# A change to a kernel

A Trainium2 kernel in raw Bass. Each change is traced through the code before it is run; then its result is given, and at the end why.

## The inputs

From the reference program:

~~~python
D_MODEL = 1024
BATCH = 1
SEQ = 256
DEPTH = 1
N_HEADS = 8
HEAD_DIM = 64
ATTN_WIDTH = N_HEADS * HEAD_DIM
CONV_WIDTH = D_MODEL // 2
CONV_KERNEL = 31
MOBA_BLOCK = 256
MOBA_TOPK = 3
Q_CHUNK = 64
D_FF = 4 * D_MODEL
EPS = 1e-6
IN_COLS = 3 * ATTN_WIDTH + 2 * CONV_WIDTH + 2 * D_MODEL
kernel_name = "hybrid_moba_conformer_conv_block"
_drawn_inputs = setup_inputs
def setup_inputs(seed: int = 0) -> dict:
    key = jax.random.key(seed)
    ks = jax.random.split(key, 20)
    n = jax.random.normal
    f = jnp.float32
    return {
        "x": n(ks[0], (BATCH, SEQ, D_MODEL), f),
        "g_mix": 1.0 + 0.02 * n(ks[1], (DEPTH, D_MODEL), f),
        "w_in": n(ks[2], (DEPTH, D_MODEL, IN_COLS), f) * D_MODEL ** -0.5,
        "b_glu": 0.02 * n(ks[3], (DEPTH, 2 * CONV_WIDTH), f),
        "w_dw": n(ks[4], (DEPTH, CONV_KERNEL, CONV_WIDTH), f) * CONV_KERNEL ** -0.5,
        "b_dw": 0.02 * n(ks[5], (DEPTH, CONV_WIDTH), f),
        "ln_g": 1.0 + 0.02 * n(ks[6], (DEPTH, CONV_WIDTH), f),
        "ln_b": 0.02 * n(ks[7], (DEPTH, CONV_WIDTH), f),
        "w_conv_pw": n(ks[8], (DEPTH, CONV_WIDTH, D_MODEL), f) * CONV_WIDTH ** -0.5,
        "b_conv_pw": 0.02 * n(ks[9], (DEPTH, D_MODEL), f),
        "w_attn_up": n(ks[10], (DEPTH, ATTN_WIDTH, D_MODEL), f) * ATTN_WIDTH ** -0.5,
        "w_out": n(ks[11], (DEPTH, D_MODEL, D_MODEL), f) * D_MODEL ** -0.5,
        "g_ffn": 1.0 + 0.02 * n(ks[12], (DEPTH, D_MODEL), f),
        "w_ff1": n(ks[13], (DEPTH, D_MODEL, D_FF), f) * D_MODEL ** -0.5,
        "w_ff2": n(ks[14], (DEPTH, D_FF, D_MODEL), f) * D_FF ** -0.5,
        "g_final": 1.0 + 0.02 * n(ks[15], (D_MODEL,), f),
    }
def setup_inputs(seed=0):
    import zlib
    import numpy as np
    out = dict(_drawn_inputs(seed))
    spreads = {}
    factors = {'g_mix': 6.01,
     'b_glu': 8.0,
     'b_dw': 12.966,
     'ln_g': 26.14,
     'ln_b': 26.5,
     'b_conv_pw': 18.977,
     'g_ffn': 8.832,
     'g_final': 8.102}
    for name, (base, spread) in spreads.items():
        noise = np.random.default_rng([zlib.crc32(name.encode()), seed]).standard_normal(out[name].shape)
        drawn = base * np.exp(spread * noise) if base else spread * noise
        out[name] = __import__('jax').numpy.asarray(drawn.astype(out[name].dtype))
    for name, factor in factors.items():
        out[name] = (out[name] * factor).astype(out[name].dtype)
    return out
~~~

## The kernel

This version passes the check below. Parts that the changes do not touch are left out, as marked.

~~~python
from contextlib import ExitStack
import concourse.bass as bass
from concourse import mybir
P = 128
T = 256
TT = T // P
D = 1024
KD = D // P
HEADS, HD = 8, 64
A = HEADS * HD
C = D // 2
CC = C // P
TAPS = 31
F = 4 * D
W = 512
HK = 4
EPS = 1e-6
SCALE = HD ** -0.5
MASKED = -1e30
SLOTS = 4
WARM = 9
AHEAD = 3
AHEAD_LOOP = 2
ORDER = [3, 4, 0, 1, 2, 5, 6, 7, 8]
UG, Q, K, V, GA, GC = 1, 2, 3, 4, 5, 7
U_ATTN = 2 * len(ORDER)
U_CONV = U_ATTN + 2
U_OUT = U_CONV + 2
U_FF = U_OUT + 4
FB = F // W
U_LOOP = U_FF + 2
U_LAST = U_LOOP + 4 * (FB - 1)
UNITS = U_LAST + 2
assert U_LOOP % SLOTS == 0
S_VEC = 1
GLU_AT = {2: 0, 4: 1}
S_QT, S_KT = 6, 8
S_ATT = 9
PAIRS = HEADS // 2
S_OT = S_ATT + 6
S_BIAS = 13
S_LN = 16
S_SILU = U_ATTN
CONV = [(tap, c) for tap in range(10) for c in (0, 1)]
CONV += [(tap, c) for tap in range(10) for c in (2, 3)]
CONV += [(tap, c) for tap in range(10, TAPS) for c in range(4)]
CONV_AT = {2: 6, 3: 14, 4: 9, 5: 9, 6: 9, 7: 9, 8: 9, 9: 10, 10: 10, 11: 10, 12: 10, 13: 10, 14: 9}
assert len(CONV) == sum(CONV_AT.values()) == TAPS * 4
F32 = mybir.dt.float32
F32R = mybir.dt.float32r
BF16 = mybir.dt.bfloat16
ALU = mybir.AluOpType
ACT = mybir.ActivationFunctionType
AX = mybir.AxisListType
V_BGLU, V_BDW, V_LNG, V_LNB, V_GFFN = 0, 8, 12, 16, 20
VROWS = 28
def conv_share(step):
    first = sum(CONV_AT[m] for m in CONV_AT if m < step)
    return range(first, first + CONV_AT.get(step, 0))
def conv_before(m):
    tap, c = CONV[m]
    return CONV.index((tap - 1, c))
def build(nc, x, g_mix, w_in, b_glu, w_dw, b_dw, ln_g, ln_b, w_conv_pw, b_conv_pw,
          w_attn_up, w_out, g_ffn, w_ff1, w_ff2, g_final, out):
    x_v = x.rearrange("b (t p) d -> p (b t) d", p=P)
    out_v = out.rearrange("b (t p) d -> p (b t) d", p=P)
    win_v = w_in.rearrange("l (c p) n -> p (l c) n", p=P)
    wattn_v = w_attn_up.rearrange("l (c p) n -> p (l c) n", p=P)
# ... lines 69 to 72 left out
    def unit_source(n):
# ... lines 74 to 84 left out
        return wff1_v[:, HK * (n - U_FF):HK * (n - U_FF) + HK, 0:W]
    def glu_source(n, part):
        b, half = divmod(n, 2)
        col = (ORDER[0] + part) * W + b * W // 2
        return win_v[:, HK * half:HK * half + HK, col:col + W // 2]
    with ExitStack() as ctx:
        def sb(name, shape, dt=F32):
            return ctx.enter_context(nc.sbuf_tensor(name, shape, dt))
        def sem(name):
            return ctx.enter_context(nc.semaphore(name))
# ... lines 95 to 99 left out
        b_hi = sb("b_hi", [P, KD, T], F32R)
        b_lo = sb("b_lo", [P, KD, T], F32R)
        res = sb("res", [P, TT, D])
        nat = sb("nat", [P, TT, D])
        gates = sb("gates", [P, 2, TT, D])
        v_nat = sb("v_nat", [P, TT, A])
        qk_t = sb("qk_t", [P, 2, CC, T])
        probs = sb("probs", [P, 768])
        probs_t = sb("probs_t", [P, 768])
        o_nat = sb("o_nat", [P, TT, A])
        PAD = TAPS - 1
        z = sb("z", [P, CC, PAD + T])
        conv = sb("conv", [P, CC, T])
        zn = sb("zn", [P, TT, C])
        gmix = sb("gmix", [P, KD])
        vec = sb("vec", [P, VROWS])
        dw = sb("dw", [P, TAPS * CC])
# ... lines 117 to 120 left out
        ident_b = sb("ident_b", [P, P], BF16)
        mask_b = sb("mask_b", [P, T], BF16)
# ... lines 123 to 130 left out
        mean_var = sb("mean_var", [P, TT, 2])
        ln_var = sb("ln_var", [P, TT])
        smax = sb("smax", [P, PAIRS, 4])
        nbias = sb("nbias", [P, PAIRS, 4])
        psums = sb("psums", [P, PAIRS, 4])
        rinv = sb("rinv", [P, PAIRS, 4])
        gmix_rows = o_nat[0:KD, 0, 2 * P:3 * P]
        vec_rows = o_nat[0:VROWS, 0, 0:P]
        dw_rows = o_nat[0:TAPS * CC, 1, 0:P]
        bias_raw = gfin_bc
        hid = nat[:, 0, :].rearrange("p (c t) -> p c t", c=4)
        hid_sq = nat[:, 1, :].rearrange("p (c t) -> p c t", c=4)
        silu_x = zn[:, :, :].rearrange("p t c -> p (t c)").rearrange("p (c t) -> p c t", c=CC)
        ps = ctx.enter_context(nc.psum_tensor("ps", [P, 8, W], F32))
        TB, SB0 = 4, 6
        def x_chunk(k):
            bank = (4, 5, 2, 3)[k // 2]
            return ps[:, bank, k % 2 * T:k % 2 * T + T]
        def tile_chunks(bank, t):
            return ps[:, bank + t, :].rearrange("p (c t) -> p c t", c=4)
        def chunks(bank):
            return ps[:, bank:bank + 2, :].rearrange("p b n -> p (b n)").rearrange("p (c t) -> p c t", c=4)
        raw_full = [sem(f"raw_full{i}") for i in range(SLOTS)]
        x_full = [sem(f"x_full{t}") for t in range(TT)]
        first_full = sem("first_full")
        first_hi = sem("first_hi")
        first_lo = sem("first_lo")
# ... lines 158 to 162 left out
        vec_full = sem("vec_full")
# ... lines 164 to 167 left out
        const_made = sem("const_made")
        ident_made = sem("ident_made")
        vec_tr = sem("vec_tr")
        vec_made = sem("vec_made")
# ... lines 172 to 175 left out
        ms_made = sem("ms_made")
        rstd_made = sem("rstd_made")
        evac = sem("evac")
        glu_tr = sem("glu_tr")
        glu_sig = sem("glu_sig")
        z_made = sem("z_made")
        conv_step = sem("conv_step")
        conv_tr = sem("conv_tr")
        ln_chain = sem("ln_chain")
        zn_made = sem("zn_made")
        zn_tr = sem("zn_tr")
        silu_sig = sem("silu_sig")
        silu_lin = sem("silu_lin")
# ... lines 189 to 195 left out
        nbias_made = sem("nbias_made")
        exp_made = sem("exp_made")
        p_tr = sem("p_tr")
        pt_made = sem("pt_made")
        pv_done = sem("pv_done")
        rinv_made = sem("rinv_made")
        o_made = sem("o_made")
        o_tr = sem("o_tr")
        o_hi = sem("o_hi")
        o_lo = sem("o_lo")
        bias_zero = sem("bias_zero")
        bias_full = sem("bias_full")
        bias_hi = sem("bias_hi")
        bias_split = sem("bias_split")
# ... lines 210 to 233 left out
        def raw_count(n):
            return 16 * (n // SLOTS + 2)
        @block.sync
        def _(sp):
            def load(n, source):
                if n >= SLOTS:
                    sp.wait_ge(lo_made, n - SLOTS + 1)
                sp.dma_start(raw[:, n % SLOTS], source).then_inc(raw_full[n % SLOTS], 16)
            def load_halves(n, rows, full):
                for part in range(2):
                    sp.dma_start(raw[:, n, rows, part * W // 2:(part + 1) * W // 2],
                                 glu_source(n, part)[:, rows]).then_inc(full, 16)
            for t in range(TT):
                sp.dma_start(res[:, t], x_v[:, t]).then_inc(x_full[t], 16)
            load_halves(0, slice(0, 2), first_full)
            load_halves(0, slice(2, HK), raw_full[0])
            for n in range(1, U_LOOP):
                if n // 2 <= UG:
                    load_halves(n, slice(0, HK), raw_full[n])
                else:
                    load(n, unit_source(n))
                if n == 1:
                    for row, v in ((V_BGLU, b_glu), (V_BDW, b_dw), (V_LNG, ln_g), (V_LNB, ln_b), (V_GFFN, g_ffn)):
                        rows = v.shape[1] // P
                        sp.dma_start(o_nat[row:row + rows, 0, 0:P], v.rearrange("l (c p) -> (l c) p", p=P)).then_inc(vec_full, 16)
                    sp.dma_start(dw_rows, w_dw.rearrange("l j (c p) -> (l j c) p", p=P)).then_inc(vec_full, 16)
                if n == 8:
                    sp.wait_ge(bias_zero, 1)
                    for row in (0, 32):
                        sp.dma_start(bias_raw[row:row + 1, :], b_conv_pw[:, :]).then_inc(bias_full, 16)
                if n == 22:
                    sp.wait_ge(bias_hi, 1)
                    sp.wait_ge(bias_split, 1)
                    sp.dma_start(gfin_bc[:], g_final.rearrange("(a d) -> a d", a=1).to_broadcast([P, D])).then_inc(bc_full, 16)
            with sp.Fori(0, FB - 1) as i:
                for j in range(4):
                    if j < 2:
                        source = wff1_v[:, HK * j:HK * j + HK, bass.ds(i * W + W, W)]
                    else:
                        source = wff2_v[bass.ds(i, 1), :, :, (j - 2) * W:(j - 1) * W].rearrange("f p c n -> p (f c) n")
                    sp.wait_ge(lo_made, i * 4 + (U_LOOP + j - SLOTS + 1))
                    sp.dma_start(raw[:, j], source).then_inc(raw_full[j], 16)
            for j in range(2):
                load(U_LAST + j, wff2_v[FB - 1, :, :, j * W:j * W + W])
            for t in range(TT):
                sp.wait_ge(out_made, t + 1)
                sp.dma_start(out_v[:, t, 0:W], res[:, t, 0:W]).then_inc(stored, 16)
            sp.wait_ge(stored, 32 * TT)
        @block.gpsimd
# ... lines 283 to 298 left out
            def inverse_root(k, source, count):
                pool.wait_ge(ms_made, count)
                n = source.shape[1]
                nc.gpsimd.tensor_tensor(rstd[:, k, 0:n], source, half_neg[:, 0:n], ALU.pow).then_inc(rstd_made, 1)
# ... lines 303 to 311 left out
        def _(act):
            act.dma_start(gmix_rows, g_mix.rearrange("l (c p) -> (l c) p", p=P)).then_inc(gmix_full, 16)
            def high(n):
                act.wait_ge(raw_full[n % SLOTS], raw_count(n))
                if n >= SLOTS:
                    act.wait_ge(used, n - SLOTS + 1)
                part = slice(0, HK) if n else slice(2, HK)
                nc.scalar.copy(w_hi[:, n % SLOTS, part], raw[:, n % SLOTS, part]).then_inc(hi_made, 1)
# ... lines 320 to 334 left out
            def take(b):
                bank = 2 * (b % 2)
                act.wait_ge(used, 2 * b + 2)
                if b == 0:
                    act.wait_ge(rstd_made, 1)
                if b == Q:
                    act.wait_ge(glu_tr, CC)
                if b < 2 or b in (Q, K):
                    dst, fn = nat[:, :, (b % 2) * W:(b % 2) * W + W], ACT.Copy
                elif b == V:
                    dst, fn = v_nat[:], ACT.Copy
                else:
                    g, col = divmod(b - GA, 2)
                    dst, fn = gates[:, g, :, col * W:col * W + W], ACT.Sigmoid
                for t in range(TT):
                    last = nc.scalar.activation(dst[:, t], ps[:, bank + t], fn, scale=rstd[:, 0, t:t + 1])
                last.then_inc(evac, 1)
            def qk_out(i, bank):
                act.wait_ge(qk_tr, i + 1)
                nc.scalar.copy(qk_t[:, i], chunks(bank)).then_inc(qk_made, 1)
            def exps(p):
                act.wait_ge(nbias_made, p + 1)
                for h in range(2):
                    nc.scalar.activation(probs[:, 256 * h:256 * h + 256], ps[:, SB0 + h, 0:256], ACT.Exp,
                                         bias=nbias[:, p, h:h + 1], scale=SCALE, accum_out=psums[:, p, h:h + 1])
                for h in range(2):
                    last = nc.scalar.activation(probs[:, 512 + 128 * h:640 + 128 * h], ps[:, SB0 + h, 256:384],
                                                ACT.Exp, bias=nbias[:, p, 2 + h:3 + h], scale=SCALE,
                                                accum_out=psums[:, p, 2 + h:3 + h])
                last.then_inc(exp_made, 1)
            def probs_out(p):
                act.wait_ge(p_tr, p + 1)
                if p:
                    act.wait_ge(pv_done, p)
                nc.scalar.copy(probs_t[:], ps[:, TB:TB + 2, :].rearrange("p b n -> p (b n)")[:, 0:768]).then_inc(pt_made, 1)
            for n in range(U_LOOP):
                if n + AHEAD < U_LOOP + AHEAD_LOOP:
                    high(n + AHEAD)
                if n == S_VEC:
                    act.wait_ge(vec_tr, 1)
                    nc.scalar.copy(vec[:], ps[:, SB0 + 1, 0:VROWS]).then_inc(vec_made, 1)
                    nc.scalar.copy(dw[:], ps[:, SB0 + 1, P:P + TAPS * CC]).then_inc(vec_made, 1)
                if n in GLU_AT:
                    act.wait_ge(vec_made, 1)
                    for c in (2 * GLU_AT[n], 2 * GLU_AT[n] + 1):
                        act.wait_ge(glu_tr, c + 1)
                        nc.scalar.activation(conv[:, c], ps[:, TB + c, T:2 * T], ACT.Sigmoid,
                                             bias=vec[:, V_BGLU + CC + c:V_BGLU + CC + c + 1]).then_inc(glu_sig, 1)
                if n == S_QT:
                    qk_out(0, TB)
                if n == S_KT:
                    qk_out(1, SB0)
                if n == S_BIAS:
                    act.wait_ge(bias_full, 32)
                    nc.scalar.copy(bias_rows[:], bias_raw[:]).then_inc(bias_hi, 1)
                if n < U_ATTN and n % 2 == 1 and n // 2 < GA:
                    take(n // 2)
                if S_ATT + 1 <= n <= S_ATT + PAIRS:
                    probs_out(n - S_ATT - 1)
                if S_ATT <= n < S_ATT + PAIRS:
                    exps(n - S_ATT)
                if n == S_ATT + PAIRS - 1:
                    take(GA)
                if n < U_ATTN and n % 2 == 1 and n // 2 > GA:
                    take(n // 2)
                if n == S_OT:
                    act.wait_ge(o_tr, 1)
                    nc.scalar.copy(b_hi[:, 0:CC], chunks(TB)).then_inc(o_hi, 1)
                if n == S_SILU:
                    for c in range(CC):
                        act.wait_ge(zn_tr, 1)
                        nc.scalar.activation(conv[:, c], chunks(SB0)[:, c], ACT.Sigmoid, bias=vec[:, V_LNB + c:V_LNB + c + 1],
                                             scale=vec[:, V_LNG + c:V_LNG + c + 1]).then_inc(silu_sig, 1)
                    for half in range(2):
                        act.wait_ge(silu_made, half + 1)
                        pair = slice(2 * half, 2 * half + 2)
                        nc.scalar.copy(b_hi[:, CC + 2 * half:CC + 2 * half + 2], silu_x[:, pair]).then_inc(cz_hi, 1)
                if n in (U_CONV + 1, U_OUT):
                    col, bank = n - U_CONV - 1, (TB, SB0)[n - U_CONV - 1]
                    for t in range(TT):
                        act.wait_ge(m_tr, 2 * col + t + 1)
                        nc.scalar.copy(a_hi[:, 4 * col:4 * col + 4, t * P:t * P + P], tile_chunks(bank, t)).then_inc(m_hi, 1)
                if n in (U_OUT + 3, U_FF):
                    half = 0 if n == U_OUT + 3 else 1
                    act.wait_ge(h_tr, half + 1)
                    for c in range(4):
                        k = 4 * half + c
                        nc.scalar.activation(b_hi[:, k], chunks(2 - 2 * half)[:, c], ACT.Copy,
                                             scale=vec[:, V_GFFN + k:V_GFFN + k + 1]).then_inc(h_hi, 1)
                if n == U_FF:
                    for t in range(TT):
                        nc.scalar.activation(nat[:, t], res[:, t], ACT.Square,
                                             accum_out=sq_sum[:, 1, t:t + 1]).then_inc(sq_made, 1)
            def relu_out(blocks, units):
                for half in range(2):
                    if half == 0:
                        act.wait_ge(ff1_half, blocks)
                    else:
                        act.wait_ge(used, units)
                    pair = slice(2 * half, 2 * half + 2)
                    nc.scalar.activation(hid[:, pair], ps[:, TB + 2 * half:TB + 2 * half + 2, 0:T],
                                         ACT.Relu).then_inc(relu_made, 1)
            def hidden_high(dst, blocks):
                act.wait_ge(square_made, blocks)
                nc.scalar.copy(dst[:, 0:4], hid_sq).then_inc(f_hi, 1)
# ... lines 440 to 466 left out
        def _(dve):
            def low(n):
                dve.wait_ge(hi_made, n + 1)
                nc.vector.tensor_tensor(w_lo[:, n % SLOTS], raw[:, n % SLOTS], w_hi[:, n % SLOTS].bitcast(F32),
                                        ALU.subtract).then_inc(lo_made, 1)
# ... lines 472 to 475 left out
            for pair in range(4):
                dve.wait_ge(xt_hi, 2 * pair + 2)
                for k in (2 * pair, 2 * pair + 1):
                    nc.vector.scalar_tensor_tensor(out=a_lo[:, k], in0=x_chunk(k), scalar=gmix[:, k:k + 1],
                                                   in1=a_hi[:, k].bitcast(F32), op0=ALU.mult,
                                                   op1=ALU.subtract).then_inc(xt_lo, 1)
                if pair == 0:
                    dve.wait_ge(first_hi, 1)
                    nc.vector.tensor_tensor(w_lo[:, 0, 0:2], raw[:, 0, 0:2], w_hi[:, 0, 0:2].bitcast(F32),
                                            ALU.subtract).then_inc(first_lo, 1)
                if pair == 1:
                    dve.wait_ge(hi_made, 1)
                    nc.vector.tensor_tensor(w_lo[:, 0, 2:HK], raw[:, 0, 2:HK], w_hi[:, 0, 2:HK].bitcast(F32),
                                            ALU.subtract).then_inc(lo_made, 1)
            low(1)
            low(2)
            dve.wait_ge(sq_made, TT)
            nc.vector.tensor_scalar(ms[:, 0], sq_sum[:, 0, 0:TT], 1.0 / D, EPS, ALU.mult, ALU.add).then_inc(ms_made, 1)
            def conv_products(step):
                for m in conv_share(step):
                    tap, c = CONV[m]
                    if tap == 0:
                        nc.vector.tensor_scalar(conv[:, c], z[:, c, 0:T], dw[:, c:c + 1], vec[:, V_BDW + c:V_BDW + c + 1],
                                                ALU.mult, ALU.add).then_inc(conv_step, 1)
                    else:
                        dve.wait_ge(conv_step, conv_before(m) + 1)
                        w = tap * CC + c
                        nc.vector.scalar_tensor_tensor(out=conv[:, c], in0=z[:, c, tap:tap + T], scalar=dw[:, w:w + 1],
                                                       in1=conv[:, c], op0=ALU.mult, op1=ALU.add).then_inc(conv_step, 1)
            def row_max(p):
                dve.wait_ge(scored, p + 1)
                nc.vector.tensor_reduce(smax[:, p, 0:2], ps[:, SB0:SB0 + 2, 0:256], AX.X,
                                        ALU.max).then_inc(max_made, 1)
                nc.vector.tensor_reduce(smax[:, p, 2:4], ps[:, SB0:SB0 + 2, 256:384], AX.X,
                                        ALU.max).then_inc(max_made, 1)
                dve.wait_ge(max_made, 2 * p + 2)
                nc.vector.tensor_scalar(nbias[:, p], smax[:, p], -SCALE, None, ALU.mult).then_inc(nbias_made, 1)
            def inverse(p):
                dve.wait_ge(exp_made, p + 1)
                nc.vector.reciprocal(rinv[:, p], psums[:, p]).then_inc(rinv_made, 1)
            def o_out(p):
                dve.wait_ge(pv_done, p + 1)
                dve.wait_ge(rinv_made, p + 1)
                for s in range(2):
                    last = nc.vector.tensor_tensor(
                        o_nat[:, 1 - s, 128 * p:128 * p + 128].rearrange("p (h d) -> p h d", h=2),
                        ps[:, SB0:SB0 + 2, 384 + HD * s:384 + HD * s + HD],
                        rinv[:, p, 2 * s:2 * s + 2].rearrange("p (h a) -> p h a", a=1).to_broadcast([P, 2, HD]), ALU.mult)
                last.then_inc(o_made, 1)
            def tile_products(n, t):
                if t == 0:
                    dve.wait_ge(tile_done, n - U_CONV + 1)
                else:
                    dve.wait_ge(used, n + 1)
            for n in range(U_LOOP):
                if n in GLU_AT:
                    dve.wait_ge(vec_made, 2)
                    for c in (2 * GLU_AT[n], 2 * GLU_AT[n] + 1):
                        dve.wait_ge(glu_sig, c + 1)
                        nc.vector.scalar_tensor_tensor(out=z[:, c, PAD:PAD + T], in0=ps[:, TB + c, 0:T],
                                                       scalar=vec[:, V_BGLU + c:V_BGLU + c + 1], in1=conv[:, c],
                                                       op0=ALU.add, op1=ALU.mult).then_inc(z_made, 1)
                    dve.wait_ge(z_made, 2 * GLU_AT[n] + 2)
                    dve.wait_ge(const_made, 4)
                if S_ATT + 2 <= n < S_ATT + 2 + PAIRS:
                    o_out(n - S_ATT - 2)
                if S_ATT + 1 <= n < S_ATT + 1 + PAIRS:
                    inverse(n - S_ATT - 1)
                if S_ATT <= n < S_ATT + PAIRS:
                    row_max(n - S_ATT)
                if n == S_OT:
                    dve.wait_ge(o_hi, 1)
                    nc.vector.tensor_tensor(b_lo[:, 0:CC], chunks(TB), b_hi[:, 0:CC].bitcast(F32),
                                            ALU.subtract).then_inc(o_lo, 1)
                if n == S_LN:
                    dve.wait_ge(conv_tr, 1)
                    for t in range(TT):
                        nc.vector.bn_stats(stats[:, t], ps[:, TB + t]).then_inc(ln_chain, 1)
                    dve.wait_ge(ln_chain, TT)
                    for t in range(TT):
                        last = nc.vector.bn_aggr(mean_var[:, t], stats[:, t])
                    last.then_inc(zn_made, 1)
                    dve.wait_ge(zn_made, 1)
                    nc.vector.tensor_scalar(ln_var[:], mean_var[:, :, 1], EPS, None, ALU.add).then_inc(ms_made, 1)
                    dve.wait_ge(rstd_made, 2)
                    for t in range(TT):
                        nc.vector.tensor_scalar(zn[:, t], ps[:, TB + t], mean_var[:, t, 0:1], rstd[:, 1, t:t + 1],
                                                ALU.subtract, ALU.mult).then_inc(zn_made, 1)
                if n == S_SILU:
                    dve.wait_ge(zn_tr, 1)
                    for half in range(2):
                        dve.wait_ge(silu_sig, 2 * half + 2)
                        for c in (2 * half, 2 * half + 1):
                            nc.vector.tensor_scalar(silu_x[:, c], chunks(SB0)[:, c], vec[:, V_LNG + c:V_LNG + c + 1],
                                                    vec[:, V_LNB + c:V_LNB + c + 1], ALU.mult, ALU.add).then_inc(silu_lin, 1)
                        dve.wait_ge(silu_lin, 2 * half + 2)
                        pair = slice(2 * half, 2 * half + 2)
# ... lines 573 to 605 left out
                if n in (U_OUT + 3, U_FF):
                    half = 0 if n == U_OUT + 3 else 1
                    for c in range(4):
                        k = 4 * half + c
                        dve.wait_ge(h_hi, k // 2 * 2 + 2)
                        nc.vector.scalar_tensor_tensor(out=b_lo[:, k], in0=chunks(2 - 2 * half)[:, c],
                                                       scalar=vec[:, V_GFFN + k:V_GFFN + k + 1],
                                                       in1=b_hi[:, k].bitcast(F32), op0=ALU.mult,
                                                       op1=ALU.subtract).then_inc(h_lo, 1)
                if n in (U_OUT + 2, U_OUT + 3):
                    col = n - U_OUT - 2
                    for t in range(TT):
                        tile_products(n, t)
                        part = res[:, t, col * W:col * W + W]
                        nc.vector.tensor_tensor(part, ps[:, 2 * (1 - col) + t], part, ALU.add).then_inc(res2, 1)
                if n == U_FF:
                    dve.wait_ge(sq_made, 2 * TT)
                    nc.vector.tensor_scalar(ms[:, 1], sq_sum[:, 1, 0:TT], 1.0 / D, EPS, ALU.mult, ALU.add).then_inc(ms_made, 1)
                    dve.wait_ge(ms_made, 3)
                    nc.vector.reciprocal(rsq[:], ms[:, 1]).then_inc(rsq_made, 1)
                if n + AHEAD < U_LOOP + AHEAD_LOOP:
                    low(n + AHEAD)
                conv_products(n)
            def hidden_square(blocks):
                dve.wait_ge(relu_made, blocks * 2)
                dve.wait_ge(f_lo, blocks - 1)
                nc.vector.tensor_tensor(hid_sq, hid, hid, ALU.mult).then_inc(square_made, 1)
            def hidden_low(hi, lo, blocks):
                dve.wait_ge(f_hi, blocks)
                nc.vector.tensor_tensor(lo[:, 0:4], hid_sq, hi[:, 0:4].bitcast(F32), ALU.subtract).then_inc(f_lo, 1)
            dve.wait_ge(relu_made, 2)
            nc.vector.tensor_tensor(hid_sq, hid, hid, ALU.mult).then_inc(square_made, 1)
            with dve.Fori(0, FB - 1) as i:
                for j in range(4):
                    slot = (j + AHEAD_LOOP) % SLOTS
                    dve.wait_ge(hi_made, i * 4 + (U_LOOP + j + AHEAD_LOOP + 1))
                    nc.vector.tensor_tensor(w_lo[:, slot], raw[:, slot], w_hi[:, slot].bitcast(F32),
                                            ALU.subtract).then_inc(lo_made, 1)
                    if j == 0:
                        hidden_low(a_hi, a_lo, i + 1)
# ... lines 646 to 670 left out
        def _(pe):
            def transpose(dst, src):
                return nc.tensor.transpose(dst, src, ident[0:src.shape[0], 0:src.shape[0]])
            def transpose_chunks(bank, source):
                for c in range(4):
                    for t in range(TT):
                        last = transpose(chunks(bank)[:, c, t * P:t * P + P], source(t, c))
                return last
            def products(slot, k, hi, lo, bank, t, start, stop, low_sem=None):
                dst = ps[:, bank]
                tok = slice(t * P, t * P + P)
                nc.tensor.matmul(dst, lo[:, tok], w_hi[:, slot, k], start=start, stop=False)
                nc.tensor.matmul(dst, hi[:, tok], w_hi[:, slot, k], start=False, stop=False)
                if low_sem is not None:
                    pe.wait_ge(low_sem, 1)
                return nc.tensor.matmul(dst, hi[:, tok], w_lo[:, slot, k], start=False, stop=stop)
            def weights(n):
                pe.wait_ge(hi_made, n + 1)
                pe.wait_ge(lo_made, n + 1)
            def unit(n, hi, lo, first, bank, start, stop, between=None, place=HK - 1, tiles=False):
                weights(n)
                for t in range(TT):
                    for k in range(HK):
                        last = products(n % SLOTS, k, hi[:, first + k], lo[:, first + k], bank(t), t,
                                        start and k == 0, stop and k == HK - 1)
                        if tiles and t == 0 and k == HK - 1:
                            last.then_inc(tile_done, 1)
                        if t == 0 and k == place and between is not None:
                            between()
                last.then_inc(used, 1)
# ... lines 701 to 704 left out
            pe.wait_ge(gmix_full, 16)
            transpose(ps[:, SB0, 0:KD], gmix_rows).then_inc(gmix_tr, 1)
            for t in range(TT):
                pe.wait_ge(x_full[t], 16)
# ... lines 709 to 718 left out
                    weights(0)
                for t in range(TT):
                    last = products(0, k, a_hi[:, k], a_lo[:, k], t, t, k == 0, False,
                                    first_lo if k == 0 and t == 0 else None)
            last.then_inc(used, 1)
            def scores(p):
                if p >= 2:
                    pe.wait_ge(o_made, p - 1)
                for s, at, keys in ((1, 0, 256), (0, 256, 128)):
                    for h in range(2):
                        rows = slice(HD * h, HD * h + HD)
                        nc.tensor.matmul(ps[:, SB0 + h, at:at + keys], qk_t[rows, 0, p, s * P:s * P + P],
                                         qk_t[rows, 1, p, 0:keys], start=True, stop=False)
                    for h in range(2):
                        last = nc.tensor.matmul(ps[:, SB0 + h, at:at + keys], ident_b[:], mask_b[:, T - keys:T],
                                                start=False, stop=True)
                last.then_inc(scored, 1)
            def probs_transposed(p):
                pe.wait_ge(exp_made, p + 1)
                if p:
                    pe.wait_ge(pt_made, p)
                for blk in range(6):
                    o = blk * P
                    last = transpose(ps[:, TB + o // W, o % W:o % W + P], probs[:, o:o + P])
                last.then_inc(p_tr, 1)
            def values(p):
                pe.wait_ge(pt_made, p + 1)
                if p:
                    pe.wait_ge(o_made, p)
                if p + 2 <= PAIRS:
                    pe.wait_ge(exp_made, p + 2)
                for s in range(2):
                    for h in range(2):
                        head = slice(HD * (2 * p + h), HD * (2 * p + h) + HD)
                        o = 384 + HD * s
                        n_keys = 2 - s
                        for kb in range(n_keys):
                            at = 256 * h + P * kb if s == 0 else 512 + P * h
                            last = nc.tensor.matmul(ps[:, SB0 + h, o:o + HD], probs_t[:, at:at + P], v_nat[:, kb, head],
                                                    start=kb == 0, stop=kb == n_keys - 1)
                last.then_inc(pv_done, 1)
            def glu_transposed(hb):
                pe.wait_ge(vec_made, 2)
                pe.wait_ge(evac, hb + 1)
                for c in (2 * hb, 2 * hb + 1):
                    for part in range(2):
                        for t in range(TT):
                            col = hb * W + part * (W // 2) + c % 2 * P
                            last = transpose(ps[:, TB + c, part * T + t * P:part * T + t * P + P], nat[:, t, col:col + P])
                    last.then_inc(glu_tr, 1)
            for n in range(1, U_ATTN):
                b, half = divmod(n, 2)
                if n == 1:
                    pe.wait_ge(xt_lo, KD)
                if half == 0 and b >= 2:
                    pe.wait_ge(evac, b - 1)
                unit(n, a_hi, a_lo, HK * half, lambda t: 2 * (b % 2) + t, half == 0, half == 1,
                     (lambda: glu_transposed(GLU_AT[n])) if n in GLU_AT else None)
                if n == S_VEC:
                    pe.wait_ge(vec_full, 16 * 6)
                    transpose(ps[:, SB0 + 1, 0:VROWS], vec_rows)
                    transpose(ps[:, SB0 + 1, P:P + TAPS * CC], dw_rows).then_inc(vec_tr, 1)
                if n == S_QT:
                    pe.wait_ge(evac, Q + 1)
                    pe.wait_ge(z_made, CC)
                    transpose_chunks(TB, lambda t, c: nat[:, t, c * P:c * P + P]).then_inc(qk_tr, 1)
                if n == S_KT:
                    pe.wait_ge(evac, K + 1)
                    transpose_chunks(SB0, lambda t, c: nat[:, t, W + c * P:W + c * P + P]).then_inc(qk_tr, 1)
                if S_ATT + 2 <= n < S_ATT + 2 + PAIRS:
                    if n == S_ATT + 2:
                        pe.wait_ge(evac, V + 1)
                    values(n - S_ATT - 2)
                if S_ATT + 1 <= n <= S_ATT + PAIRS:
                    probs_transposed(n - S_ATT - 1)
                if S_ATT <= n < S_ATT + PAIRS:
                    if n == S_ATT:
                        pe.wait_ge(qk_made, 2)
                        pe.wait_ge(ident_made, 3)
                    scores(n - S_ATT)
                if n == S_OT:
                    pe.wait_ge(o_made, PAIRS)
                    transpose_chunks(TB, lambda t, c: o_nat[:, t, c * P:c * P + P]).then_inc(o_tr, 1)
                if n == S_LN:
                    pe.wait_ge(conv_step, TAPS * CC)
                    pe.wait_ge(o_lo, 1)
                    for t in range(TT):
                        for c in range(CC):
                            last = transpose(ps[:, TB + t, c * P:c * P + P], conv[:, c, t * P:t * P + P])
                    last.then_inc(conv_tr, 1)
            def zn_transposed():
                pe.wait_ge(zn_made, 1 + TT)
                transpose_chunks(SB0, lambda t, c: zn[:, t, c * P:c * P + P]).then_inc(zn_tr, 1)
            def merged_transposed(col, bank):
                for t in range(TT):
                    pe.wait_ge(merged, 2 * col + t + 1)
                    for c in range(4):
                        last = transpose(tile_chunks(bank, t)[:, c], nat[:, t, col * W + c * P:col * W + c * P + P])
                    last.then_inc(m_tr, 1)
            def res_transposed(col):
                pe.wait_ge(res2, 2 * col + 2)
                transpose_chunks(2 - 2 * col, lambda t, c: res[:, t, col * W + c * P:col * W + c * P + P]).then_inc(h_tr, 1)
            for col in range(2):
                pe.wait_ge(o_lo, 1)
                pe.wait_ge(evac, len(ORDER) - 1 + col)
                unit(U_ATTN + col, b_hi, b_lo, 0, lambda t: 2 * (1 - col) + t, True, True,
                     zn_transposed if U_ATTN + col == S_SILU else None)
# ... lines 826 to 888 left out
_INS = ['x', 'g_mix', 'w_in', 'b_glu', 'w_dw', 'b_dw', 'ln_g', 'ln_b', 'w_conv_pw', 'b_conv_pw',
        'w_attn_up', 'w_out', 'g_ffn', 'w_ff1', 'w_ff2', 'g_final']
_OUTS = [((1, 256, 1024), 'float32')]
def kernel(**inputs):
# ... lines 893 to 898 left out
    for name in _INS:
        a = _np.ascontiguousarray(inputs[name])
        arrays[f"in_{name}_dram"] = a
        args.append(nc.dram_tensor(f"in_{name}_dram", a.shape, _mybir.dt.from_np(a.dtype), kind="ExternalInput").ap())
    for i, (shape, dtype) in enumerate(_OUTS):
        dt = _mybir.dt.from_np(_np.dtype(dtype))
        args.append(nc.dram_tensor(f"out_{i}_dram", shape, dt, kind="ExternalOutput").ap())
# ... lines 906 to 910 left out
~~~

## The check

Each version is built for the chip and then run in the instruction-level simulator with its race detector on. The run must end, and the outputs must be finite and agree with the reference within bounds. A version can fail by a data race, a semaphore race, a deadlock, NaN or inf, wrong values, a read of memory that it has not written, or a refusal by the build. The simulator fills memory that was never written with NaN and refuses most reads of bytes that still belong to an earlier tile.

## Change 1, to the kernel above

~~~diff
--- before.py
+++ after.py
@@ -37,15 +37,15 @@
 S_QT, S_KT = 6, 8
 S_ATT = 9
 PAIRS = HEADS // 2
-S_OT = S_ATT + 6
+S_OLO = S_ATT + 6
 S_BIAS = 13
 S_LN = 16
 S_SILU = U_ATTN
-CONV = [(tap, c) for tap in range(10) for c in (0, 1)]
-CONV += [(tap, c) for tap in range(10) for c in (2, 3)]
+CONV = [(tap, c) for tap in range(1, 10) for c in (0, 1)]
+CONV += [(tap, c) for tap in range(1, 10) for c in (2, 3)]
 CONV += [(tap, c) for tap in range(10, TAPS) for c in range(4)]
-CONV_AT = {2: 6, 3: 14, 4: 9, 5: 9, 6: 9, 7: 9, 8: 9, 9: 10, 10: 10, 11: 10, 12: 10, 13: 10, 14: 9}
-assert len(CONV) == sum(CONV_AT.values()) == TAPS * 4
+CONV_AT = {2: 6, 3: 12, 4: 9, 5: 9, 6: 9, 7: 9, 8: 9, 9: 10, 10: 10, 11: 10, 12: 10, 13: 9, 14: 8}
+assert len(CONV) == sum(CONV_AT.values()) == (TAPS - 1) * 4
 F32 = mybir.dt.float32
 F32R = mybir.dt.float32r
 BF16 = mybir.dt.bfloat16
@@ -59,7 +59,7 @@
     return range(first, first + CONV_AT.get(step, 0))
 def conv_before(m):
     tap, c = CONV[m]
-    return CONV.index((tap - 1, c))
+    return CONV.index((tap - 1, c)) if tap > 1 else None
 def build(nc, x, g_mix, w_in, b_glu, w_dw, b_dw, ln_g, ln_b, w_conv_pw, b_conv_pw,
           w_attn_up, w_out, g_ffn, w_ff1, w_ff2, g_final, out):
     x_v = x.rearrange("b (t p) d -> p (b t) d", p=P)
@@ -106,7 +106,7 @@
         qk_t = sb("qk_t", [P, 2, CC, T])
         probs = sb("probs", [P, 768])
         probs_t = sb("probs_t", [P, 768])
-        o_nat = sb("o_nat", [P, TT, A])
+        o_t = sb("o_t", [P, CC, T])
         PAD = TAPS - 1
         z = sb("z", [P, CC, PAD + T])
         conv = sb("conv", [P, CC, T])
@@ -134,9 +134,9 @@
         nbias = sb("nbias", [P, PAIRS, 4])
         psums = sb("psums", [P, PAIRS, 4])
         rinv = sb("rinv", [P, PAIRS, 4])
-        gmix_rows = o_nat[0:KD, 0, 2 * P:3 * P]
-        vec_rows = o_nat[0:VROWS, 0, 0:P]
-        dw_rows = o_nat[0:TAPS * CC, 1, 0:P]
+        gmix_rows = o_t[0:KD, 2, 0:P]
+        vec_rows = o_t[0:VROWS, 0, 0:P]
+        dw_rows = o_t[0:TAPS * CC, 1, 0:P]
         bias_raw = gfin_bc
         hid = nat[:, 0, :].rearrange("p (c t) -> p c t", c=4)
         hid_sq = nat[:, 1, :].rearrange("p (c t) -> p c t", c=4)
@@ -148,6 +148,8 @@
             return ps[:, bank, k % 2 * T:k % 2 * T + T]
         def tile_chunks(bank, t):
             return ps[:, bank + t, :].rearrange("p (c t) -> p c t", c=4)
+        def o_pair():
+            return ps[:, TB + 1, T:2 * T]
         def chunks(bank):
             return ps[:, bank:bank + 2, :].rearrange("p b n -> p (b n)").rearrange("p (c t) -> p c t", c=4)
         raw_full = [sem(f"raw_full{i}") for i in range(SLOTS)]
@@ -179,6 +181,7 @@
         glu_tr = sem("glu_tr")
         glu_sig = sem("glu_sig")
         z_made = sem("z_made")
+        conv_first = sem("conv_first")
         conv_step = sem("conv_step")
         conv_tr = sem("conv_tr")
         ln_chain = sem("ln_chain")
@@ -199,8 +202,8 @@
         pt_made = sem("pt_made")
         pv_done = sem("pv_done")
         rinv_made = sem("rinv_made")
-        o_made = sem("o_made")
-        o_tr = sem("o_tr")
+        norm_made = sem("norm_made")
+        ot_made = sem("ot_made")
         o_hi = sem("o_hi")
         o_lo = sem("o_lo")
         bias_zero = sem("bias_zero")
@@ -255,7 +258,7 @@
                 if n == 1:
                     for row, v in ((V_BGLU, b_glu), (V_BDW, b_dw), (V_LNG, ln_g), (V_LNB, ln_b), (V_GFFN, g_ffn)):
                         rows = v.shape[1] // P
-                        sp.dma_start(o_nat[row:row + rows, 0, 0:P], v.rearrange("l (c p) -> (l c) p", p=P)).then_inc(vec_full, 16)
+                        sp.dma_start(o_t[row:row + rows, 0, 0:P], v.rearrange("l (c p) -> (l c) p", p=P)).then_inc(vec_full, 16)
                     sp.dma_start(dw_rows, w_dw.rearrange("l j (c p) -> (l j c) p", p=P)).then_inc(vec_full, 16)
                 if n == 8:
                     sp.wait_ge(bias_zero, 1)
@@ -362,6 +365,19 @@
                                                 ACT.Exp, bias=nbias[:, p, 2 + h:3 + h], scale=SCALE,
                                                 accum_out=psums[:, p, 2 + h:3 + h])
                 last.then_inc(exp_made, 1)
+            def normalise(p):
+                act.wait_ge(rinv_made, p + 1)
+                act.wait_ge(exp_made, p + 1)
+                for h in range(2):
+                    part = probs[:, 256 * h:256 * h + 256]
+                    nc.scalar.activation(part, part, ACT.Copy, scale=rinv[:, p, h:h + 1])
+                for h in range(2):
+                    part = probs[:, 512 + 128 * h:640 + 128 * h]
+                    last = nc.scalar.activation(part, part, ACT.Copy, scale=rinv[:, p, 2 + h:3 + h])
+                last.then_inc(norm_made, 1)
+            def o_out(p):
+                act.wait_ge(pv_done, p + 1)
+                nc.scalar.copy(o_t[:, p], o_pair()).then_inc(ot_made, 1)
             def probs_out(p):
                 act.wait_ge(p_tr, p + 1)
                 if p:
@@ -380,6 +396,12 @@
                         act.wait_ge(glu_tr, c + 1)
                         nc.scalar.activation(conv[:, c], ps[:, TB + c, T:2 * T], ACT.Sigmoid,
                                              bias=vec[:, V_BGLU + CC + c:V_BGLU + CC + c + 1]).then_inc(glu_sig, 1)
+                    act.wait_ge(vec_made, 2)
+                    act.wait_ge(const_made, 4)
+                    for c in (2 * GLU_AT[n], 2 * GLU_AT[n] + 1):
+                        act.wait_ge(z_made, c + 1)
+                        nc.scalar.activation(conv[:, c], z[:, c, 0:T], ACT.Identity, scale=dw[:, c:c + 1],
+                                             bias=vec[:, V_BDW + c:V_BDW + c + 1]).then_inc(conv_first, 1)
                 if n == S_QT:
                     qk_out(0, TB)
                 if n == S_KT:
@@ -389,17 +411,20 @@
                     nc.scalar.copy(bias_rows[:], bias_raw[:]).then_inc(bias_hi, 1)
                 if n < U_ATTN and n % 2 == 1 and n // 2 < GA:
                     take(n // 2)
+                if S_ATT + 2 <= n < S_ATT + 2 + PAIRS:
+                    o_out(n - S_ATT - 2)
                 if S_ATT + 1 <= n <= S_ATT + PAIRS:
                     probs_out(n - S_ATT - 1)
                 if S_ATT <= n < S_ATT + PAIRS:
                     exps(n - S_ATT)
+                    normalise(n - S_ATT)
                 if n == S_ATT + PAIRS - 1:
                     take(GA)
                 if n < U_ATTN and n % 2 == 1 and n // 2 > GA:
                     take(n // 2)
-                if n == S_OT:
-                    act.wait_ge(o_tr, 1)
-                    nc.scalar.copy(b_hi[:, 0:CC], chunks(TB)).then_inc(o_hi, 1)
+                if n == S_OLO:
+                    act.wait_ge(ot_made, PAIRS)
+                    nc.scalar.copy(b_hi[:, 0:CC], o_t[:]).then_inc(o_hi, 1)
                 if n == S_SILU:
                     for c in range(CC):
                         act.wait_ge(zn_tr, 1)
@@ -494,14 +519,13 @@
             def conv_products(step):
                 for m in conv_share(step):
                     tap, c = CONV[m]
-                    if tap == 0:
-                        nc.vector.tensor_scalar(conv[:, c], z[:, c, 0:T], dw[:, c:c + 1], vec[:, V_BDW + c:V_BDW + c + 1],
-                                                ALU.mult, ALU.add).then_inc(conv_step, 1)
+                    if tap == 1:
+                        dve.wait_ge(conv_first, c + 1)
                     else:
                         dve.wait_ge(conv_step, conv_before(m) + 1)
-                        w = tap * CC + c
-                        nc.vector.scalar_tensor_tensor(out=conv[:, c], in0=z[:, c, tap:tap + T], scalar=dw[:, w:w + 1],
-                                                       in1=conv[:, c], op0=ALU.mult, op1=ALU.add).then_inc(conv_step, 1)
+                    w = tap * CC + c
+                    nc.vector.scalar_tensor_tensor(out=conv[:, c], in0=z[:, c, tap:tap + T], scalar=dw[:, w:w + 1],
+                                                   in1=conv[:, c], op0=ALU.mult, op1=ALU.add).then_inc(conv_step, 1)
             def row_max(p):
                 dve.wait_ge(scored, p + 1)
                 nc.vector.tensor_reduce(smax[:, p, 0:2], ps[:, SB0:SB0 + 2, 0:256], AX.X,
@@ -513,15 +537,6 @@
             def inverse(p):
                 dve.wait_ge(exp_made, p + 1)
                 nc.vector.reciprocal(rinv[:, p], psums[:, p]).then_inc(rinv_made, 1)
-            def o_out(p):
-                dve.wait_ge(pv_done, p + 1)
-                dve.wait_ge(rinv_made, p + 1)
-                for s in range(2):
-                    last = nc.vector.tensor_tensor(
-                        o_nat[:, 1 - s, 128 * p:128 * p + 128].rearrange("p (h d) -> p h d", h=2),
-                        ps[:, SB0:SB0 + 2, 384 + HD * s:384 + HD * s + HD],
-                        rinv[:, p, 2 * s:2 * s + 2].rearrange("p (h a) -> p h a", a=1).to_broadcast([P, 2, HD]), ALU.mult)
-                last.then_inc(o_made, 1)
             def tile_products(n, t):
                 if t == 0:
                     dve.wait_ge(tile_done, n - U_CONV + 1)
@@ -537,16 +552,8 @@
                                                        op0=ALU.add, op1=ALU.mult).then_inc(z_made, 1)
                     dve.wait_ge(z_made, 2 * GLU_AT[n] + 2)
                     dve.wait_ge(const_made, 4)
-                if S_ATT + 2 <= n < S_ATT + 2 + PAIRS:
-                    o_out(n - S_ATT - 2)
-                if S_ATT + 1 <= n < S_ATT + 1 + PAIRS:
-                    inverse(n - S_ATT - 1)
                 if S_ATT <= n < S_ATT + PAIRS:
                     row_max(n - S_ATT)
-                if n == S_OT:
-                    dve.wait_ge(o_hi, 1)
-                    nc.vector.tensor_tensor(b_lo[:, 0:CC], chunks(TB), b_hi[:, 0:CC].bitcast(F32),
-                                            ALU.subtract).then_inc(o_lo, 1)
                 if n == S_LN:
                     dve.wait_ge(conv_tr, 1)
                     for t in range(TT):
@@ -625,7 +632,13 @@
                     nc.vector.reciprocal(rsq[:], ms[:, 1]).then_inc(rsq_made, 1)
                 if n + AHEAD < U_LOOP + AHEAD_LOOP:
                     low(n + AHEAD)
+                if S_ATT <= n < S_ATT + PAIRS:
+                    inverse(n - S_ATT)
                 conv_products(n)
+                if n == S_OLO:
+                    dve.wait_ge(o_hi, 1)
+                    nc.vector.tensor_tensor(b_lo[:, 0:CC], o_t[:], b_hi[:, 0:CC].bitcast(F32),
+                                            ALU.subtract).then_inc(o_lo, 1)
             def hidden_square(blocks):
                 dve.wait_ge(relu_made, blocks * 2)
                 dve.wait_ge(f_lo, blocks - 1)
@@ -722,40 +735,34 @@
                                     first_lo if k == 0 and t == 0 else None)
             last.then_inc(used, 1)
             def scores(p):
-                if p >= 2:
-                    pe.wait_ge(o_made, p - 1)
                 for s, at, keys in ((1, 0, 256), (0, 256, 128)):
                     for h in range(2):
                         rows = slice(HD * h, HD * h + HD)
                         nc.tensor.matmul(ps[:, SB0 + h, at:at + keys], qk_t[rows, 0, p, s * P:s * P + P],
                                          qk_t[rows, 1, p, 0:keys], start=True, stop=False)
                     for h in range(2):
-                        last = nc.tensor.matmul(ps[:, SB0 + h, at:at + keys], ident_b[:], mask_b[:, T - keys:T],
+                        last = nc.tensor.matmul(ps[:, SB0 + h, at + keys - P:at + keys], ident_b[:], mask_b[:, P:T],
                                                 start=False, stop=True)
                 last.then_inc(scored, 1)
             def probs_transposed(p):
-                pe.wait_ge(exp_made, p + 1)
+                pe.wait_ge(norm_made, p + 1)
                 if p:
                     pe.wait_ge(pt_made, p)
-                for blk in range(6):
-                    o = blk * P
-                    last = transpose(ps[:, TB + o // W, o % W:o % W + P], probs[:, o:o + P])
+                for h in range(2):
+                    for blk, at in enumerate((512 + P * h, 256 * h, 256 * h + P)):
+                        o = (3 * h + blk) * P
+                        last = transpose(ps[:, TB + o // W, o % W:o % W + P], probs[:, at:at + P])
                 last.then_inc(p_tr, 1)
             def values(p):
                 pe.wait_ge(pt_made, p + 1)
                 if p:
-                    pe.wait_ge(o_made, p)
-                if p + 2 <= PAIRS:
-                    pe.wait_ge(exp_made, p + 2)
-                for s in range(2):
+                    pe.wait_ge(ot_made, p)
+                for kb in range(2):
                     for h in range(2):
                         head = slice(HD * (2 * p + h), HD * (2 * p + h) + HD)
-                        o = 384 + HD * s
-                        n_keys = 2 - s
-                        for kb in range(n_keys):
-                            at = 256 * h + P * kb if s == 0 else 512 + P * h
-                            last = nc.tensor.matmul(ps[:, SB0 + h, o:o + HD], probs_t[:, at:at + P], v_nat[:, kb, head],
-                                                    start=kb == 0, stop=kb == n_keys - 1)
+                        at = 3 * h * P + 2 * P * kb
+                        last = nc.tensor.matmul(o_pair()[HD * h:HD * h + HD, kb * P:T], v_nat[:, kb, head],
+                                                probs_t[:, at:at + T - kb * P], start=kb == 0, stop=kb == 1)
                 last.then_inc(pv_done, 1)
             def glu_transposed(hb):
                 pe.wait_ge(vec_made, 2)
@@ -796,12 +803,9 @@
                         pe.wait_ge(qk_made, 2)
                         pe.wait_ge(ident_made, 3)
                     scores(n - S_ATT)
-                if n == S_OT:
-                    pe.wait_ge(o_made, PAIRS)
-                    transpose_chunks(TB, lambda t, c: o_nat[:, t, c * P:c * P + P]).then_inc(o_tr, 1)
                 if n == S_LN:
-                    pe.wait_ge(conv_step, TAPS * CC)
-                    pe.wait_ge(o_lo, 1)
+                    pe.wait_ge(conv_step, (TAPS - 1) * CC)
+                    pe.wait_ge(ot_made, PAIRS)
                     for t in range(TT):
                         for c in range(CC):
                             last = transpose(ps[:, TB + t, c * P:c * P + P], conv[:, c, t * P:t * P + P])
~~~

### Trace

1. The hunks in order.
 - Constants: S_OT becomes S_OLO = 15. CONV drops tap 0; CONV_AT and its total change.
 - conv_before returns None for tap 1.
 - o_nat [P,2,512] becomes o_t [P,4,256], with the row views gmix_rows, vec_rows and dw_rows moved.
 - o_pair(): PSUM bank 5, columns 256..511.
 - Semaphores: conv_first, norm_made and ot_made in; o_made and o_tr out.
 - SP: the vector rows load into o_t.
 - ACT: normalise, o_out, tap 0 of the convolution, the o_hi copy from o_t.
 - DVE: conv_products without tap 0, o_out removed, inverse moved, o_lo moved after conv_products.
 - PE: scores, probs_transposed and values rewritten; the o_tr transpose removed; S_LN waits changed.

2. Schedule counts. Steps 2 and 3 give 6 + 12 = 18 (9 taps, channels 0 and 1). Steps 4 and 5 give 18. Steps 6 to 8 give 27, steps 9 to 12 give 40, and 9 + 8 make 84 = 21 * 4. The total is 120 = 30 * 4, so the assert holds. conv_step now counts exactly the entries of CONV, so `conv_before(m) + 1` still names the right completion. For (10, c) the index is that of (9, c), issued earlier.

3. Does tap 0 on ACT race with the gate held in conv? ACT writes the sigmoid into conv[:, c], DVE reads it and increments z_made, and ACT waits `z_made, c + 1` before rewriting conv[:, c]. The pad columns of z are covered by `const_made, 4`, and dw by `vec_made, 2`. DVE's tap 1 waits `conv_first, c + 1`; the increments come in order c = 0..3. Could the new ACT wait close a cycle at n = 2? DVE needs glu_sig 1 and 2, both issued earlier by ACT, and low(4) needs hi_made 5, from high(4) at n = 1. No cycle. Identity with [P,1] scale and bias has the ACTIVATE form.

4. o_t storage: 4 * 256 * 4 = 4096 bytes, equal to o_nat. Rows sit in chunk 0 (28 partitions), chunk 1 (124) and chunk 2 (8), disjoint. ACT overwrites chunk p only after pv_done p+1, which PE raises long after its transposes of those rows. Each o_out writes all 128 partitions and 256 columns, so the later full read of o_t finds written bytes.

5. Mask narrowing. For s=1 the mask now covers columns 128..255, and for s=0 columns 256..383, both with mask_b[:, 128:256]. The old code put mask_b[:, 0:128] on keys 0..127 of query tile 1, where causality masks nothing. The mask's filling is left out. Each mask matmul follows its start matmul, so written bits are set in its columns. The s=0 start clears bank bits but not the finished s=1 data. Columns 0..127 get no stop flag, which per the Trainium skill's PSUM page has no effect on hardware.

6. Layout of probs_t. For h the blocks at 3h*128 are probs[512+128h] (queries 0..127, keys 0..127), probs[256h] (queries 128..255, keys 0..127) and probs[256h+128] (the same queries, keys 128..255). For h=1: 384, 512, 640. `at = 3 * h * P + 2 * P * kb`: kb=0, h=1 reads 384..639 into all 256 queries; kb=1 reads 640..767 into columns 128..255. The product is V^T by P^T, [64, queries], at partitions 64h, giving attention columns 128p + 64h as rows of chunk p. That matches b_hi's layout. Normalisation uses rinv[h] for tile 1 and rinv[2+h] for tile 0, as psums was filled. Output starts at partitions 0 and 64 are legal column tiles, and start clears only their own quadrants.

7. Removed waits in scores: o_made p-1 guarded banks 6 and 7 against DVE's o_out. Outputs no longer lie there. scores(p) follows probs_transposed(p-1), which waits `norm_made, p`, hence after exps(p-1) and row_max(p-1). For p=0, qk_made 2 covers bank 6/7 reads. This closes. The removed exp_made p+2 in values guarded those same banks, so it is no longer needed.

8. Bank 5 now has two uses: transposed probabilities in columns 0..255 and o_pair in 256..511. Is every ACT read of it ordered against PE writes? At n = 11 PE runs unit 11, then values(0), whose last matmul raises pv_done to 1, then probs_transposed(1). The latter waits `norm_made, 2` and `pt_made, 1`. ACT raised norm_made 2 in normalise(1) at n = 10 and pt_made 1 in probs_out(0) at n = 10. Both were met earlier.
 ACT at n = 11 runs high(14), then o_out(0): `act.wait_ge(pv_done, 1)` and a copy from `ps[:, TB + 1, T:2 * T]`, which is bank 5. Only afterwards comes probs_out(1).
 Thus, after values(0), ACT may read bank 5 while PE issues its transposes. Those land at o = 0, 128, 256, 384 in bank 4, then o = 512 and 640 in bank 5, columns 0..255, all 128 partitions.

9. Can another wait order that pair? ot_made is awaited only in values(p) (`if p: pe.wait_ge(ot_made, p)`) and at S_LN. values(1) comes at n = 12, after probs_transposed(1). exp_made and norm_made for pair 1 precede o_out(0) on ACT, so they say nothing about it. Nothing orders the read with the write. The same happens at n = 12 (o_out(1), probs_transposed(2)) and n = 13 (o_out(2), probs_transposed(3)).

10. Do disjoint columns excuse it? The Trainium skill's PSUM page says a TensorE write and a ScalarE read of one bank and quadrant collide whatever the addresses, with wrong data read. The surviving code separates engines by whole bank: DVE waits `xt_hi, 2 * pair + 2` before reading either half of a bank. In time, PE starts four bank 4 transposes as ACT wakes for a 256-column copy, so overlap on bank 5 is likely.

11. Remaining places. values(p) waits pt_made p+1, so probs_out(p) has left bank 5, and ot_made p covers o_out(p-1). probs_t is protected by pv_done p in probs_out. probs is rewritten by exps(p) after p_tr p. inverse(0) at DVE step 9 follows row_max(0) and low(12), whose hi_made 13 ACT gives first; exps precede normalise, so there is no cycle. S_OLO: ot_made 4 comes from n = 14, and o_lo is awaited before U_ATTN. S_LN waits ot_made 4 before writing banks 4 and 5.

12. Arithmetic, counts and progress hold. The fault is in bank 5: o_out(p) on ACT against probs_transposed(p+1) on PE, first at n = 11. The forecast is a PSUM bank conflict. The remaining doubt is whether the detector counts disjoint columns of one bank.

Verdict before the run: it fails with a data race (chance of passing: 23 in 100).

### Result

The version failed with a data race.

~~~text
PsumBankConflict: PSUM bank conflict (core 0): Activation READ(ps) and the earlier PE WRITE(ps) both use PSUM bank 5, partitions 0-31, and nothing orders them: the earlier instruction is PE instruction #380 and engine Activation is only synchronized with PE instructions through #374.
Prior Instruction I-1503 :  PE Matmult out=[dt.float32@ps_set+2688:[[4096, 128], [1, 128]]] in=[dt.float32@ident_set:[[128, 128], [1, 128]], dt.float32@probs_set+384:[[768, 128], [1, 128]]] start_tensor_calc=True stop_tensor_calc=True is_transpose=True tile_size=(128, 128) tile_position=(0, 0)  update:S[p_tr]++1
Current Instruction I-340 : ACT TensorCopy wait:S[pv_done]>=1 out=[dt.float32@o_t_set:[[1024, 128], [1, 256]]] in=[dt.float32@ps_set+2816:[[4096, 128], [1, 256]]]  update:S[ot_made]++1
~~~

## Trying a fix

Steps 8 and 9 found it. `ps_set+2688` is bank 5, column 128, the last transpose of probs_transposed(1); `ps_set+2816` is column 256, the copy of o_out(0). That copy waits only for pv_done 1, and no PE wait before instruction #380 names ot_made. PE needs that wait.

~~~diff
--- before.py
+++ after.py
@@ -748,4 +748,5 @@
                 pe.wait_ge(norm_made, p + 1)
                 if p:
+                    pe.wait_ge(ot_made, p)
                     pe.wait_ge(pt_made, p)
                 for h in range(2):
~~~

Before pair p's transposes, `ot_made` at least p means that o_out(p-1) has read bank 5; this covers n = 11, 12 and 13. The risk is a cycle. values(p-1) has already issued pv_done p, and the ACT work ahead of the copy needs earlier units, not these transposes. Increment p+1 follows values(p), after the new wait, so the count is safe. A numerical or hidden later fault remains possible. Chance of passing: 88 in 100.

The patched version passed the check.

The pass confirms that `pe.wait_ge(ot_made, p)` cures the conflict without a deadlock in the simulator; the patched version was not run on a chip. The wait stands before all six transposes, so it also gives up the overlap of the four in bank 4 with the copy, though only the last two write bank 5. The later `ot_made` wait in `values(p)` is now redundant, since PE has already awaited the same count.

## Why change 1 failed

The deciding rule, from the Trainium skill's PSUM page, is one bank and quadrant, whatever the columns. By that page a chip is harmed when the two accesses overlap: an error is raised and the read mostly returns wrong data. Before the change the outputs lay in banks 6 and 7, and `pt_made` covered ACT's only read of banks 4 and 5 in this phase.

The trace in hindsight. Steps 8 to 10 decided it and hold on the bank 5 pair. One statement in step 9 is too wide: `ot_made` is also awaited on ACT at `S_OLO` (`act.wait_ge(ot_made, PAIRS)`). That wait comes later and does not hold PE, so the conclusion stands. The message settles the doubt of step 12: disjoint columns of one bank are reported as a conflict. Step 5 rests on left-out lines, since the filling of `mask_b` is not printed; the patched version keeps the narrowed mask matmuls and passed. "overlap on bank 5 is likely" in step 10 is a guess about timing. The later pairs named in step 9, at n = 12 and n = 13, follow from the same code, but the message names only the first.

To carry over. When a change moves a matmul result into a PSUM bank that another PE step still writes, check that each later PE write to that bank, in the 32-partition quadrants that are read, is ordered after the reader's completion or, by a wait of the reader, before the read, even where the columns are disjoint. Increments that the reading engine raises before that read do not order it.
